# A change to a kernel

A Trainium2 kernel in raw Bass. Each change is traced through the code before it is run; then its result is given, and at the end why.

## The inputs

From the reference program:

~~~python
D_MODEL = 1024
BATCH = 1
SEQ = 256
DEPTH = 2
CHUNK = 64
N_MIXERS = 2
N_CONV_LAYERS = (DEPTH + 1) // 2
N_MLA_LAYERS = DEPTH // 2
CONV_WIDTH = 31
MLA_HEADS = 8
MLA_NOPE = 128
MLA_ROPE = 64
MLA_V = 128
MLA_Q_RANK = 384
MLA_KV_RANK = 256
ROPE_THETA = 10000.0
Q_BLOCK = 128
PEER_HEADS = 8
PEER_N_KEYS = 128
PEER_N_EXPERTS = PEER_N_KEYS * PEER_N_KEYS
PEER_D_QUERY = 256
PEER_TOPK = 16
PEER_TOKEN_BLOCK = 128
LN_EPS = 1e-5
RMS_EPS = 1e-6
DEEPNORM_ALPHA = (2 * DEPTH) ** 0.25
DEEPNORM_BETA = (8 * DEPTH) ** -0.25
kernel_name = 'hybrid_conv_mla_peer_deepnorm'
_drawn_inputs = setup_inputs
def setup_inputs(seed: int = 0) -> dict:
    key = jax.random.key(seed)
    ks = jax.random.split(key, 32)
    f32 = jnp.float32
    D, L, Lc, Lm = D_MODEL, DEPTH, N_CONV_LAYERS, N_MLA_LAYERS
    nrm = lambda k, shape, s: jax.random.normal(k, shape, f32) * s
    gain = lambda k, shape: 1.0 + 0.02 * jax.random.normal(k, shape, f32)
    x = jax.random.normal(ks[0], (BATCH, SEQ, D), f32)
    offsets = jax.random.randint(ks[1], (BATCH, 1), 0, 4096, dtype=jnp.int32)
    positions = offsets + jnp.arange(SEQ, dtype=jnp.int32)[None, :]
    return {
        'x': x,
        'positions': positions,
        'conv_w_in': nrm(ks[2], (Lc, D, 2 * D), D ** -0.5),
        'conv_b_in': nrm(ks[3], (Lc, 2 * D), 0.02),
        'conv_w_dw': nrm(ks[4], (Lc, CONV_WIDTH, D), CONV_WIDTH ** -0.5),
        'conv_b_dw': nrm(ks[5], (Lc, D), 0.02),
        'conv_ln_g': gain(ks[6], (Lc, D)),
        'conv_ln_b': nrm(ks[7], (Lc, D), 0.02),
        'conv_w_out': nrm(ks[8], (Lc, D, D), D ** -0.5 * DEEPNORM_BETA),
        'conv_b_out': nrm(ks[9], (Lc, D), 0.02),
        'mla_w_in': nrm(ks[10], (Lm, D, MLA_Q_RANK + MLA_KV_RANK + MLA_ROPE), D ** -0.5),
        'mla_q_norm': gain(ks[11], (Lm, MLA_Q_RANK)),
        'mla_kv_norm': gain(ks[12], (Lm, MLA_KV_RANK)),
        'mla_w_uq': nrm(ks[13], (Lm, MLA_Q_RANK, MLA_HEADS * (MLA_NOPE + MLA_ROPE)), MLA_Q_RANK ** -0.5),
        'mla_w_uk': nrm(ks[14], (Lm, MLA_KV_RANK, MLA_HEADS * MLA_NOPE), MLA_KV_RANK ** -0.5),
        'mla_w_uv': nrm(ks[15], (Lm, MLA_KV_RANK, MLA_HEADS * MLA_V), MLA_KV_RANK ** -0.5 * DEEPNORM_BETA),
        'mla_w_out': nrm(ks[16], (Lm, MLA_HEADS * MLA_V, D), (MLA_HEADS * MLA_V) ** -0.5 * DEEPNORM_BETA),
        'peer_w_q': nrm(ks[17], (L, D, PEER_HEADS * PEER_D_QUERY), D ** -0.5),
        'peer_sub_keys': nrm(ks[18], (L, 2, PEER_N_KEYS, PEER_D_QUERY // 2), (PEER_D_QUERY // 2) ** -0.5),
        'peer_u': nrm(ks[19], (L, PEER_N_EXPERTS, D), D ** -0.5),
        'peer_v': nrm(ks[20], (L, PEER_N_EXPERTS, D), DEEPNORM_BETA),
        'ln1_g': gain(ks[21], (L, D)),
        'ln1_b': nrm(ks[22], (L, D), 0.02),
        'ln2_g': gain(ks[23], (L, D)),
        'ln2_b': nrm(ks[24], (L, D), 0.02),
    }
def setup_inputs(seed=0):
    import zlib
    import numpy as np
    out = dict(_drawn_inputs(seed))
    spreads = {}
    factors = {'mla_q_norm': 8.0, 'mla_kv_norm': 8.0}
    for name, (base, spread) in spreads.items():
        noise = np.random.default_rng([zlib.crc32(name.encode()), seed]).standard_normal(out[name].shape)
        drawn = base * np.exp(spread * noise) if base else spread * noise
        out[name] = __import__('jax').numpy.asarray(drawn.astype(out[name].dtype))
    for name, factor in factors.items():
        out[name] = (out[name] * factor).astype(out[name].dtype)
    return out
~~~

## The kernel

This version passes the check below. Parts that the changes do not touch are left out, as marked.

~~~python
from contextlib import ExitStack
import concourse.bass as bass
from concourse import mybir
F32 = mybir.dt.float32
F32R = mybir.dt.float32r
F16 = mybir.dt.float16
I32 = mybir.dt.int32
U32 = mybir.dt.uint32
ACT = mybir.ActivationFunctionType
ALU = mybir.AluOpType
AX = mybir.AxisListType
P = 128
D = 1024
T = 256
HALVES = T // P
KD = D // P
# ... lines 17 to 31 left out
GLU_AT = {28: 2, 42: 3, 56: 4, 70: 5, 84: 6, 98: 7}
PRODUCTS = 6
GROUPS = 4
WARM_START, WARM_X, WARM_NORM, WARM_SILU = 10, 4, 16, 7
PER_GROUP = KD // GROUPS
HEADS = 8
NOPE, ROPE = 128, 64
Q_RANK, KV_RANK = 384, 256
KQ, KKV = Q_RANK // P, KV_RANK // P
CHUNK = 64
SCALE = float((NOPE + ROPE) ** -0.5)
MASKED = -1e30
PH = 8
NKEYS = 128
TOPK = 16
HP = 2 * PH
LOWEST = -3.0e38
# ... lines 49 to 57 stand in the diff
BATCH = 8
SETS = ((64, 2), (8, 16))
SIDE = sum(_n for _n, _ in SETS)
DT = T - SIDE
SIDE_ROOM = NKEYS * DT // T
SET_ROWS = [PH * TOPK // _groups for _, _groups in SETS]
SET_ENDS = [sum(SET_ROWS[:_i + 1]) for _i in range(len(SETS))]
SET_AT = [P - sum(_n for _n, _ in SETS[:_i + 1]) for _i in range(len(SETS))]
SIDE_GROUPS = sum(_groups for _, _groups in SETS)
SIDE_ROWS = sum(SET_ROWS)
SIDE_BUFS = 5
MINE = 0 if SET_AT[-1] < 64 else 64 if SET_AT[-1] < 96 else 96
BATCHES = DT // BATCH
PAIR_OF = [_b * (PAIRS - 3) // (BATCHES - 1) for _b in range(BATCHES)]
BATCH_OF = {_pair: _b for _b, _pair in enumerate(PAIR_OF)}
FULL_PAIRS = {2, 4, *PAIR_OF}
MERGED = PAIRS - len(FULL_PAIRS)
# ... lines 75 to 79 left out
SIDE_STEP = (115 - SIDE_GELU_AT - 2) / SIDE_ROWS
SIDE_SUMS_AT = {SIDE_GELU_AT + 2 + int(_d * SIDE_STEP): _d for _d in range(SIDE_ROWS)}
GATE_SCALE = 2.0 ** 15
assert EARLY + 2 * PAIRS == NKEYS - 1 and PAIR_OF[-1] < PAIRS
assert len(BATCH_OF) == BATCHES and len(SIDE_SUMS_AT) == SIDE_ROWS
# ... lines 85 to 95 left out
STREAM = [("conv_in", 2 * KD), ("conv_out", KD), ("wq0", HP), ("u0", NKEYS), ("v0", NKEYS),
          ("mla_in", KQ + KKV + 1), ("mla_out", KD), ("wq1", HP), ("u1", NKEYS), ("v1", NKEYS)]
FIRST, BLOCKS = {}, {}
_g = 0
for _name, _n in STREAM:
    FIRST[_name], BLOCKS[_name] = _g, _n
    _g += _n
def whole(layer, n):
    late = n - EARLY
    return n < EARLY or n == NKEYS - 1 or late // 2 in FULL_PAIRS
# ... lines 106 to 110 left out
LEAD = {"wq0": 4, "mla_in": KQ + KKV + 1, "wq1": 4}
# ... lines 112 to 117 left out
PART = KD // PARTS
# ... lines 119 to 123 left out
M_FREQ = KQ + KKV
MLA_COLS = KQ + KKV + 1
# ... lines 126 to 129 left out
def far(name, n, slot):
    FAR[FIRST[name] + n] = slot
# ... lines 132 to 143 left out
far("v0", NKEYS + 3, V_FAR_LATE)
for _n, _room in enumerate((74, 82, 90, 12, 100)):
    far("mla_out", RING + _n, _room)
for _n, _room in enumerate((112, 120, 0, 20)):
    far("wq1", _n, _room)
OUT_LOWS_POOL = [FIRST["conv_out"] + _n for _n in (1, 2, 3, 4, 5, 7)]
USED_BEFORE, RING_SLOT = {}, {}
_last = {}
for _c in range(_g):
    if _c in FULL:
        continue
    if _c in FAR:
        _home = ("far", FAR[_c])
    else:
        _home = min(range(RING), key=lambda slot: _last.get(slot, slot - RING))
        RING_SLOT[_c] = _home
# ... lines 160 to 174 stand in the diff
for _c in range(_g):
    _slot = min(range(RAW + len(extra_rooms(_c))), key=lambda slot: _last.get(slot, slot - 2 * RAW))
    if _slot in _last:
        BEFORE[_c] = _last[_slot]
    _last[_slot] = _c
    _loads[_slot] = _loads.get(_slot, 0) + 1
    RAW_SLOT[_c], LANDED[_c] = _slot, 16 * _loads[_slot]
    if _c not in FULL:
        _highs += 1
        _lows[_slot] = _lows.get(_slot, 0) + 1
        HIGHS[_c], LOWS[_c] = _highs, _lows[_slot]
SLOTS = 1 + max(RAW_SLOT.values())
def last_high(c):
    n = c - FIRST["v0"] if c < FIRST["mla_in"] else c - FIRST["v1"]
    return min(_g - 1, c + RING + max(0, n - GROW_FROM + 1) // GROW_EVERY)
def a_after(c):
# ... lines 191 to 202 left out
def bank_of(n):
    return (n + RING) % BANKS
def pair_banks(pair):
    first = bank_of(EARLY + 2 * pair)
    return slice(first, first + 2)
def merged_rank(pair):
    return sum(p not in FULL_PAIRS for p in range(pair + 1))
def gated_tokens(pair):
    return BATCH * sum(p <= pair for p in PAIR_OF)
def program(nc, x_rows, x_cols, positions, conv_par, diag, mla_par, ln_par, keys, w_uq, w_uk, w_uv,
            u_rows, blocks, out):
    with ExitStack() as ctx:
        def sb(name, shape, dtype=F32):
            return ctx.enter_context(nc.sbuf_tensor(name, shape, dtype))
        def sem(name):
            return ctx.enter_context(nc.semaphore(name))
# ... lines 219 to 227 stand in the diff
        xT = sb("xT", [P, KD, 2, T], F32R)
        xT_high, xT_low = xT[:, :, 0, :], xT[:, :, 1, :]
        cross = sb("cross", [P, 2, T])
        x = sb("x", [P, HALVES, D])
        aux = sb("aux", [P, 3 * D])
        ident = sb("ident", [P, P])
        ones = sb("ones", [P, P])
        index2 = sb("index2", [P, BATCHES, 2, BATCH, 2], F16)
        gate2 = sb("gate2", [P, BATCHES, 2, BATCH, 2], F16)
        iota16 = sb("iota16", [P, P], F16)
        warm = sb("warm", [P, 4])
        stats = sb("stats", [P, 64])
        mla_p = sb("mla_p", [P, MLA_COLS])
        picks = sb("picks", [P, 2, SIDE_ROWS])
        side_hid = sb("side_hid", [P, SIDE_ROWS])
        columns = sb("columns", [P, KD, DT])
        x_full = yT = columns
        work = ctx.enter_context(nc.psum_tensor("work", [P, 4, 512], F32))
        y = ctx.enter_context(nc.psum_tensor("y", [P, 4, 512], F32))
        def room(slot, width, dtype=None):
            flat = big[:].rearrange("p b t -> p (b t)")[:, slot * T:slot * T + width]
            return flat if dtype is None else flat.bitcast(dtype)
        hid = room(0, NKEYS * DT).rearrange("p (b t) -> p b t", t=DT)
# ... lines 251 to 257 stand in the diff
        xT_in = room(0, KD * T).rearrange("p (k t) -> p k t", k=KD)
        conv_p = room(8, CONV_COLS)
        value_gate = room(52, KD * T).rearrange("p (k t) -> p k t", k=KD)
        padded = room(14, KD * ROW).rearrange("p (k t) -> p k t", k=KD)
        conv = room(24, KD * T).rearrange("p (k t) -> p k t", k=KD)
        rows_n = room(32, HALVES * D).rearrange("p (h n) -> p h n", h=HALVES)
        row_stats = room(10, 64)
        diagonals = room(60, len(PE_CHUNKS) * TAPS * P).rearrange("p (c m) -> p c m", m=TAPS * P)
        products = room(0, PRODUCTS * T).rearrange("p (s t) -> p s t", t=T)
        pool_sums = room(40, 2 * T).rearrange("p (s t) -> p s t", s=2)
        keysT = room(73, 2 * NKEYS).rearrange("p (s n) -> p s n", s=2)
        queryT = room(112, HP * T).rearrange("p (j t) -> p j t", j=HP)
        scores = room(96, HALVES * HP * NKEYS).rearrange("p (j n) -> p j n", n=NKEYS)
        top_v = room(80, HALVES * HP * TOPK)
        cand_v = room(84, HALVES * PH * TOPK)
        cand_i = room(85, HALVES * PH * TOPK, U32)
        in_wide, shift, keep = room(86, T, U32), room(87, T, U32), room(88, T, U32)
        rank1_u, rank2_u = room(89, T, U32), room(93, T, U32)
        top_u = room(90, HALVES * HP * TOPK, U32)
        rest = [room(92, NKEYS), room(95, NKEYS)]
        gate_sum = room(94, HALVES * PH)
# ... lines 279 to 288 stand in the diff
        onehots = aux[:].bitcast(F16).rearrange("p (s q n) -> p s q n", s=2, q=3)
        chosen = aux[:, 16 * P:16 * P + 3 * T].rearrange("p (q t) -> p q t", q=3)
        lead_rows = room(60, HALVES * LEAD_COLS).rearrange("p (h n) -> p h n", h=HALVES)
        lat_rows = room(112, HALVES * 3 * T).rearrange("p (h n) -> p h n", h=HALVES)
        lat_sq = room(124, Q_RANK)
        k_rot = room(123, T).rearrange("p (s t) -> p s t", s=1)
        rms_sum, rms_root, rms_inv = (stats[:, 40 + 4 * n:44 + 4 * n] for n in range(3))
        rms_eps = stats[:, 52:53]
        angle, turns, turns_hi, turns_lo = (aux[:, 2 * D + n * T:2 * D + (n + 1) * T] for n in range(4))
        pos_i = turns_lo.bitcast(I32)
        sinT, cosT = angle, turns
        latent_n = room(118, (KQ + KKV) * T).rearrange("p (k t) -> p k t", t=T)
        k_turned = room(27, T).rearrange("p (s t) -> p s t", s=1)
        mask = room(30, 3 * P)
        queries = room(32, 12 * T).rearrange("p (j t) -> p j t", t=T)
        q_turned = room(44, 4 * T).rearrange("p (j t) -> p j t", t=T)
        turn_tmp = room(7, 4 * T).rearrange("p (j t) -> p j t", t=T)
# ... lines 306 to 310 left out
        uq_w = room(74, 12 * KQ * P).rearrange("p (j k c) -> p j k c", k=KQ, c=P)
        uk_w = room(92, HEADS * KKV * P).rearrange("p (j k c) -> p j k c", k=KKV, c=P)
        uv_w = room(100, KKV * D).rearrange("p (k n) -> p k n", n=D)
# ... lines 314 to 318 left out
        block_used = sem("block_used")
# ... lines 320 to 400 left out
        att_c = sem("attention_probsT")
        att_o = sem("attention_out")
        att_h = sem("attention_out_high")
        att_l = sem("attention_out_low")
        own_picked = sem("side_choice_copied")
        picks_in = [sem(f"side_choice_in_{n}") for n in range(len(SETS))]
        side_x_in = [sem(f"side_tokens_in_{n}") for n in range(len(SETS))]
        side_in = [sem(f"side_rows_in_{n}") for n in range(SIDE_BUFS)]
        side_used = sem("side_rows_used")
        side_gelu = sem("side_hidden_made")
        selector_ok = sem("selector_made")
        columns_done = sem("columns_combined")
        columns_low = sem("columns_low_copied")
        columns_sum = sem("columns_summed")
        side_zero = sem("side_columns_cleared")
        out_ok = sem("output_stored")
        def batches_before(layer):
# ... lines 418 to 424 stand in the diff
            return high[:, RING_SLOT[c], :]
        def low_at(c):
            if c in FAR:
                return far_homes[:, FAR[c] + 4:FAR[c] + 8, :].rearrange("p b t -> p (b t)")
            return low[:, RING_SLOT[c], :]
        def group_bank(h, g):
            bank = ((work[:, 0, :], y[:, 2, :], work[:, 1, :], y[:, 3, :]),
                    (work[:, 2, :], work[:, 0, :], work[:, 3, :], work[:, 1, :]))[h][g]
            return bank[:, 0:PER_GROUP * P].rearrange("p (k t) -> p k t", t=P)
        def row_bank(h, k):
            at = k % PART * P
            if k // PER_GROUP == GROUPS - 1:
                return y[:, 0, (PER_GROUP * h + k % PER_GROUP) * P:][:, 0:P]
            return work[:, 2 * h + k // PART, at:at + P]
        def row_group(h, g):
            if g == GROUPS - 1:
# ... lines 441 to 457 left out
        def _(sp):
            def load(name, c):
# ... lines 460 to 462 left out
                sp.dma_start(raw_at(c), src[c - FIRST[name]]).then_inc(landed[RAW_SLOT[c]], 16)
            for part in range(X_PARTS):
                ks = slice(X_PART * part, X_PART * (part + 1))
                sp.dma_start(xT_in[:, ks, :], x_cols[:, ks, :]).then_inc(xT_in_ok[part], 16)
                if part < 2:
                    cols = slice(part * D // 2, (part + 1) * D // 2)
                    sp.dma_start(raw[:, 0, cols], blocks["conv_in"][0][:, cols]).then_inc(
                        (first_landed, landed[0])[part], 16)
            sp.wait_ge(first_landed, 16)
            for part, ready in ((0, second_landed), (1, landed[1])):
                cols = slice(part * D // 2, (part + 1) * D // 2)
                sp.dma_start(raw[:, 1, cols], blocks["conv_in"][1][:, cols]).then_inc(ready, 16)
            sp.wait_ge(landed[0], 16)
            load("conv_in", 2)
            sp.wait_ge(xT_in_ok[X_PARTS - 1], 16)
            sp.dma_start(conv_p, conv_par).then_inc(conv_par_in, 16)
            sp.wait_ge(first_low, 1)
            for name, _ in STREAM:
                for c in range(max(FIRST[name], RING), end_of[name]):
                    if c in BEFORE:
                        before = BEFORE[c]
                        if before in FULL:
                            sp.wait_ge(block_used, before + 1)
                        else:
# ... lines 487 to 496 stand in the diff
            for part in range(PARTS):
                cols = slice(part * D // PARTS, (part + 1) * D // PARTS)
                sp.wait_ge(x_ready[1], PARTS * (2 * DEPTH - 1) + part + 1)
                sp.dma_start(out[1][:, cols], x[:, 1, cols]).then_inc(out_ok, 16)
            sp.wait_ge(out_ok, 16 * (1 + PARTS))
        def make_low(eng, ops, c):
            if c in FULL:
                return
            eng.wait_ge(high_made, HIGHS[c])
            ops.tensor_tensor(low_at(c), raw_at(c), high_at(c).bitcast(F32),
                              ALU.subtract).then_inc(low_made[RAW_SLOT[c]], 1)
        @block.gpsimd
        def _(pool):
            def low_stage(a, b):
                for c in range(a, b):
                    make_low(pool, nc.gpsimd, c)
# ... lines 513 to 523 left out
            nc.gpsimd.tensor_tensor(low[:, 0, right], raw[:, 0, right], high[:, 0, right].bitcast(F32),
# ... lines 525 to 538 left out
            for layer in range(DEPTH):
# ... lines 540 to 543 left out
                                        ALU.add).then_inc(x_full_ok, 1)
                pool.wait_ge(block_used, end_of[f"wq{layer}"])
                nc.gpsimd.memset(xT[:, :, :, DT:T].bitcast(F32), 0.0).then_inc(side_zero, 1)
                pool.wait_ge(own_picked, layer + 1)
                def fetch_picks(i):
                    n, groups = SETS[i]
                    mine, rows, end_row = slice(SET_AT[i], SET_AT[i] + n), SET_ROWS[i], SET_ENDS[i]
                    for g in range(groups):
                        at = slice(n * g, n * (g + 1))
                        nc.gpsimd.dma_start(picks[at, :, end_row - rows:end_row],
                                            own_picks[mine, :, rows * g:rows * (g + 1)]).then_inc(picks_in[i], 16)
                fetch_picks(0)
                def fetch_tokens(i):
                    n, groups = SETS[i]
                    for g in range(groups):
                        at = slice(n * g, n * (g + 1))
                        nc.gpsimd.dma_start(side_x[i][at], x[SET_AT[i]:SET_AT[i] + n, 1, :]).then_inc(side_x_in[i], 16)
                fetch_tokens(0)
                pool.wait_ge(picks_in[0], 16 * SETS[0][1] * (layer + 1))
                def gather(n):
                    before = 2 * SIDE_ROWS * layer + n
                    if before >= SIDE_BUFS:
                        pool.wait_ge(side_used, before - SIDE_BUFS + 1)
                    rows, at = (u_rows, n) if n < SIDE_ROWS else (v_rows, n - SIDE_ROWS)
                    nc.gpsimd.indirect_dma_start(
                        out=side_rows[before % SIDE_BUFS], out_offset=None, in_=rows,
                        in_offset=bass.IndirectOffsetOnAxis(ap=pick_ids[:, at:at + 1], axis=0),
                        element_offset=layer * NKEYS * NKEYS * D
# ... lines 572 to 578 stand in the diff
                if layer == 0:
                    pool.wait_ge(block_used, end_of["mla_in"])
                    nc.gpsimd.memset(mask, 0.0).then_inc(pool_fill, 1)
                    nc.gpsimd.memset(k_masked, 0.0).then_inc(consts, 1)
                    pool.wait_ge(pool_fill, 2)
                    nc.gpsimd.memset(mask[0:CHUNK, CHUNK:P], MASKED).then_inc(consts, 1)
                    nc.gpsimd.memset(mask[0:CHUNK, 3 * P - CHUNK:3 * P], MASKED).then_inc(consts, 1)
                    low_stage(FIRST["mla_out"] + RING, FIRST["wq1"] + LEAD["wq1"])
        @block.tensor
        def _(pe):
            def wait_low(c):
                if c in FULL:
                    pe.wait_ge(landed[RAW_SLOT[c]], LANDED[c])
                else:
                    pe.wait_ge(low_made[RAW_SLOT[c]], LOWS[c])
            def whole_products(c, out_):
                for k in range(KD):
                    mm = nc.tensor.matmul(out_, raw_at(c)[:, k * P:(k + 1) * P], x_full[:, k, :],
                                          start=(k == 0), stop=(k == KD - 1))
                mm.then_inc(block_used, 1)
            def project_merged(layer, pair):
                first = FIRST[f"u{layer}"]
                c0 = first + EARLY + 2 * pair
                for c in (c0, c0 + 1):
# ... lines 603 to 618 left out
                    mm.then_inc(block_used, 1)
            def project_block(name, c, splits=None):
# ... lines 621 to 658 left out
                mm.then_inc(block_used, 1)
            def project_wide(name, c):
# ... lines 661 to 673 left out
                mm.then_inc(block_used, 1)
# ... lines 675 to 678 left out
            def lead(name, norm, h, blocks, width, out_, turn=False):
                rows = slice(h * P, (h + 1) * P)
                for m in blocks:
# ... lines 682 to 685 left out
                    for n_in in range(D // width):
# ... lines 687 to 690 left out
                        for n, (a, w) in enumerate(((xT_high, w_high), (xT_high, w_low), (xT_low, w_high))):
                            mm = nc.tensor.matmul(out_, a[:, k, rows], w[:, cols],
                                                  start=(k == 0 and n == 0),
                                                  stop=(k == KD - 1 and n == 2))
                    if h == HALVES - 1:
                        mm.then_inc(block_used, 1)
# ... lines 697 to 704 left out
            def combine_block(a_slot, c, start, stop, halves=range(HALVES), sides=range(2)):
                w_high, w_low = high_at(c), low_at(c)
                for h in halves:
                    rows = slice(h * P, (h + 1) * P)
                    for n, (a, v) in enumerate(((xT_high, w_high), (xT_high, w_low), (xT_low, w_high))):
                        for m in sides:
                            mm = nc.tensor.matmul(y[:, 2 * h + m, :], a[:, a_slot, rows],
                                                  v[:, m * 512:(m + 1) * 512],
                                                  start=(start and n == 0), stop=(stop and n == 2))
                if HALVES - 1 in halves and 1 in sides:
                    mm.then_inc(block_used, 1)
                return mm
            def columns_wide(c, slot, k, start):
                nc.tensor.matmul(columns_bank(k), high_at(c)[:, k * P:(k + 1) * P], xT[:, slot, :, 0:DT],
                                 start=start, stop=False)
            def columns_narrow(c, slot, k, stop):
                return nc.tensor.matmul(columns_bank(k)[:, 0, :], low_at(c)[:, k * P:(k + 1) * P],
                                        xT_high[:, slot, 0:DT], start=False, stop=stop)
            def combine_columns(c, slot, chunks, start):
# ... lines 724 to 729 left out
                for k in chunks:
                    columns_wide(c, slot, k, start)
                for k in chunks:
                    mm = columns_narrow(c, slot, k, False)
# ... lines 734 to 740 left out
            def add_sides(m):
                for pick, total in zip(selector, side_sum):
                    nc.tensor.matmul(y[:, 2 + m, :], pick, total[:, m * 512:(m + 1) * 512],
                                     start=False, stop=False)
            def combine_second_half(part, norm, blocks, turn_after, wait_block=None):
                for i, n in enumerate(blocks):
# ... lines 747 to 749 left out
                    if norm % 2 == 1 and i == 0:
                        pe.wait_ge(selector_ok, norm // 2 + 1)
                        pe.wait_ge(side_used, 2 * SIDE_ROWS * (norm // 2 + 1))
# ... lines 753 to 791 left out
            def keep_clock(n):
                for _ in range(n):
# ... lines 794 to 809 left out
            for c, k in enumerate(PE_CHUNKS):
                pe.wait_ge(glu_ok, k + 1)
                pe.wait_ge(diag_in[c], 16 * DIAG_LOADS)
                for w in range(TAPS):
                    mm = nc.tensor.matmul(y[:, c, 0:T], diagonals[:, c, w * P:(w + 1) * P],
                                          padded[:, k, w:w + T], start=(w == 0), stop=(w == TAPS - 1))
                    if c == 1 and w == ROWS_AT:
# ... lines 817 to 819 left out
                        for n in range(SHARED):
                            rows = to_rows(n)
                        rows.then_inc(rows_mm, 1)
# ... lines 823 to 846 left out
            for layer in range(DEPTH):
                if layer == 1:
# ... lines 849 to 857 left out
                    turn_rows(y[:, 0, :], lat_rows[:, 0, LEAD_COLS:], KKV).then_inc(lat_turned, 1)
                    pe.wait_ge(lat_q_ok, 2)
                    pe.wait_ge(w_uq_in, 16 * 3)
                    for j in range(12 + HEADS):
                        if j >= 4:
                            pe.wait_ge(small_ok, j - 3)
                        if j == 2:
                            pe.wait_ge(kv_rows_ok, 2)
                            turn_rows(y[:, 2, :], lat_rows[:, 1, LEAD_COLS:], KKV).then_inc(lat_turned, 1)
# ... lines 867 to 869 left out
                        w, chunks, k0 = (uq_w[:, j], KQ, 0) if j < 12 else (uk_w[:, j - 12], KKV, KQ)
# ... lines 871 to 874 left out
                    def att_scores(h):
                        if h >= 2:
                            pe.wait_ge(att_m, h - 1)
                        for q in range(HALVES):
                            n = (q + 1) * P
                            cols = slice(q * P, q * P + n)
                            rows = slice(q * P, (q + 1) * P)
                            nc.tensor.matmul(work[:, h % 2, cols], queries[:, 4 + h, rows],
                                             keys_n[:, h, 0:n], start=True, stop=False)
                            mm = nc.tensor.matmul(work[:, h % 2, cols], q_turned[:, h // 2, rows],
# ... lines 885 to 912 left out
                    def value_side(h, m):
                        for k in range(KKV):
                            mm = nc.tensor.matmul(y[:, 2 * h + m, :], latent_n[:, KQ + k, h * P:(h + 1) * P],
                                                  uv_w[:, k, m * 512:(m + 1) * 512],
                                                  start=(k == 0), stop=(k == KKV - 1))
# ... lines 918 to 972 left out
                project(f"u{layer}", 1, CHOSEN_AT)
# ... lines 974 to 980 left out
                def spread(b):
                    before = batches_before(layer)
                    pe.wait_ge(hots_ok, before + b + 1)
                    if b >= 2:
                        pe.wait_ge(gated, before + b - 1)
                        pe.wait_ge(placed, before + b - 1)
# ... lines 987 to 995 left out
                project(f"u{layer}", CHOSEN_AT, EARLY)
# ... lines 997 to 1014 left out
                for c in range(first, first + FIRST_COLUMNS):
                    combine_columns(c, (c - first) % KD, range(Y_CHUNKS, KD), c == first).then_inc(block_used, 1)
                last = first + COLUMNS - LAST_COLUMNS
                for c in range(first + FIRST_COLUMNS, last):
                    wait_both(c)
                    combine_columns(c, (c - first) % KD, range(KD), False).then_inc(block_used, 1)
                for c in range(last, first + COLUMNS):
                    wait_both(c)
                for k in range(KD):
                    for c in range(last, first + COLUMNS):
                        columns_wide(c, (c - first) % KD, k, False)
                    for c in range(last, first + COLUMNS):
                        mm = columns_narrow(c, (c - first) % KD, k, c == first + COLUMNS - 1)
                        if k == KD - 1 and c < first + COLUMNS - 1:
                            mm.then_inc(block_used, 1)
                    if k < KD - 1:
                        mm.then_inc(columns_done, 1)
                mm.then_inc(block_used, 1)
                combine_tail(end_of[v] - TAIL, 2 * layer + 1, wait_both)
        @block.scalar
        def _(act):
# ... lines 1036 to 1039 left out
            def make_high(c):
# ... lines 1041 to 1045 left out
                if c in USED_BEFORE:
                    act.wait_ge(block_used, USED_BEFORE[c])
# ... lines 1048 to 1051 left out
            def project(name, empty, first=0):
                g0 = FIRST[name]
                for c in range(g0 + first, end_of[name]):
                    act.wait_ge(block_used, c + 1)
                    highs_to(c + RING)
                    empty(c - g0, work[:, c % RING, 0:T])
            def ln_rows(n, rows=None):
                for r in rows or range(LN_ROWS[n]):
# ... lines 1060 to 1092 left out
            A(high[:, 0, left], raw[:, 0, left], ACT.Copy).then_inc(first_high, 1)
            round_x(1)
            act.wait_ge(landed[0], 16)
            A(high[:, 0, right], raw[:, 0, right], ACT.Copy).then_inc(high_made, 1)
# ... lines 1097 to 1100 left out
            A(high[:, 1, left], raw[:, 1, left], ACT.Copy).then_inc(second_high, 1)
            act.wait_ge(landed[1], 16)
            A(high[:, 1, right], raw[:, 1, right], ACT.Copy).then_inc(high_made, 1)
# ... lines 1104 to 1112 left out
            for t in range(2 * KD):
# ... lines 1114 to 1116 left out
                act.wait_ge(block_used, t + 1)
# ... lines 1118 to 1166 left out
            for layer in range(DEPTH):
                if layer == 1:
# ... lines 1169 to 1184 left out
                    act.wait_ge(block_used, g0 + 4)
# ... lines 1186 to 1188 left out
                    act.wait_ge(block_used, end_of["mla_in"])
# ... lines 1190 to 1232 left out
                for h in range(HALVES):
                    if h == 0:
                        act.wait_ge(lead_mm, (1, 4)[layer])
                    else:
                        act.wait_ge(block_used, full)
                    A(lead_rows[:, h, :], y[:, 2 * h, :], ACT.Copy).then_inc(lead_copied, 1)
                for h in range(HALVES):
# ... lines 1240 to 1242 left out
                    if h == 0:
                        act.wait_ge(block_used, full + 1)
                        highs_to(full + RING)
                for c in range(full, end_of[wq]):
                    n = c - full
                    act.wait_ge(block_used, c + 1)
# ... lines 1249 to 1259 left out
                def gelu_pair(pair):
                    n, here = EARLY + 2 * pair, gated_tokens(pair)
# ... lines 1262 to 1273 left out
                for n in range(EARLY):
# ... lines 1275 to 1278 left out
                    if n + 1 < EARLY:
                        act.wait_ge(block_used, u0 + n + 2)
                    if n >= EARLY - 4:
                        highs_to(u0 + n + 4)
                act.wait_ge(chosen_ok, layer + 1)
                act.wait_ge(block_used, u0 + EARLY + 1)
                def place(b):
                    done = EARLY + 2 * PAIR_OF[b]
# ... lines 1287 to 1289 left out
                for pair in range(PAIRS):
                    n = u0 + EARLY + 2 * pair
                    act.wait_ge(block_used, n + 2)
# ... lines 1293 to 1313 left out
                act.wait_ge(block_used, u0 + NKEYS)
# ... lines 1315 to 1323 left out
                for c in range(v0, end - TAIL):
# ... lines 1325 to 1329 left out
                    if c == v0 + SIDE_GELU_AT:
                        act.wait_ge(side_used, SIDE_ROWS * (2 * layer + 1))
                        A(side_hid[:], side_hid[:], ACT.Gelu).then_inc(side_gelu, 1)
                    if c == end - TAIL - LAST_COLUMNS:
                        for k in range(KD):
                            if k < KD - 1:
                                act.wait_ge(columns_done, (KD - 1) * layer + k + 1)
                            else:
                                act.wait_ge(block_used, end - TAIL)
                            A(yT[:, k, :], columns_bank(k)[:, 1, :], ACT.Copy).then_inc(columns_low, 1)
                    act.wait_ge(block_used, c + 1)
# ... lines 1341 to 1354 left out
        def _(dve):
# ... lines 1356 to 1369 left out
            def layer_norm(n, h, end, bias_in=False, left=False):
# ... lines 1371 to 1397 left out
                else:
                    dve.wait_ge(block_used, end)
# ... lines 1400 to 1422 left out
            def select(layer):
                dve.wait_ge(score_ok, 8 * (layer + 1))
                def top16(lanes, values, indices):
                    best = [values[:, j * TOPK:(j + 1) * TOPK] for j, _, _ in lanes]
                    place = [indices[:, j * TOPK:(j + 1) * TOPK] for j, _, _ in lanes]
                    for (_, row, _), top in zip(lanes, best):
                        step_before(V.max(top[:, 0:8], row))
                    for (_, row, rest), top, at in zip(lanes, best, place):
                        V.max_index(at[:, 0:8], top[:, 0:8], row)
                        step_before(V.match_replace(rest, top[:, 0:8], row, LOWEST))
                    for (_, _, rest), top in zip(lanes, best):
                        step_before(V.max(top[:, 8:16], rest))
                    for (_, _, rest), top, at in zip(lanes, best, place):
# ... lines 1436 to 1439 left out
                tv = top_v.rearrange("p (j s k) -> p j s k", s=2, k=TOPK)
                rows = HALVES * PH
                dve.wait_ge(v_step, count[0])
                for a, b, at, high_ in ((0, TALL, 0, TOPK), (TALL, TOPK, TALL * TOPK, WIDE)):
                    shape = [P, rows, b - a, high_]
# ... lines 1445 to 1449 left out
                for j in range(0, rows, 2):
# ... lines 1451 to 1453 left out
                cv = cand_v.rearrange("p (j k) -> p j k", k=TOPK)
                shape = [P, rows, TOPK]
# ... lines 1456 to 1460 left out
                step(V.tensor_scalar(keep, in_wide, float(WIDE - TOPK), TOPK - 1.0,
# ... lines 1462 to 1465 left out
                V.scalar_tensor_tensor(rank2[:, 0], in_wide.unsqueeze(2).to_broadcast(twice),
                                       float(TALL - TALL * TOPK // WIDE),
                                       rank1_u.unsqueeze(2).to_broadcast(twice), ALU.mult, ALU.add)
                step(V.tensor_copy(rank2[:, 1], rank2_u.unsqueeze(2).to_broadcast(twice)))
                pairs = [P, T, TOPK // 2, 2]
                halved = lambda ap: ap.rearrange("p k (i d) -> p k i d", d=2)
                for side in range(2):
                    step_before(V.tensor_tensor(
                        halved(match[:, side]), rank2[:, side].unsqueeze(2).to_broadcast(pairs),
                        halved(iota16[:, 0:TOPK].unsqueeze(1).to_broadcast([P, T, TOPK])), ALU.is_equal))
                ids = ids16.rearrange("p (j s i) -> p j s i", s=2, i=TOPK)
                full = [P, rows, TOPK, TOPK]
                for side in range(2):
                    step_before(V.tensor_tensor(
                        picked[:, side].rearrange("p (j k) i -> p j k i", k=TOPK),
                        match[:, side].rearrange("p (j k) i -> p j k i", k=TOPK),
                        ids[:, :, side, :].unsqueeze(2).to_broadcast(full), ALU.mult))
                for n, (dst, src) in enumerate(((by8, picked), (by4, by8), (by2, by4))):
# ... lines 1484 to 1493 left out
                V.tensor_tensor(chosen[:, 2, :].rearrange("p (j k) -> p j k", k=TOPK), cv,
# ... lines 1495 to 1499 left out
            def make_onehots(layer, b):
                q, before = b % 2, batches_before(layer)
                if b >= 2:
                    dve.wait_ge(spread_ok, before + b - 1)
# ... lines 1504 to 1517 left out
            def gate(layer, b):
                before = batches_before(layer)
                done = EARLY + 2 * PAIR_OF[b]
                dve.wait_ge(placed, before + b + 1)
                dve.wait_ge(emptied, PROJECTED[f"u{layer}"] + done)
                here = hid[:, 0:done, b * BATCH:(b + 1) * BATCH]
                V.scalar_tensor_tensor(here, spread_gates(b)[:, 0:done, :], 1.0 / GATE_SCALE, here,
                                       ALU.mult, ALU.mult).then_inc(gated, 1)
            def add_cross(layer, pair):
                dve.wait_ge(cross_ok, MERGED * layer + merged_rank(pair))
                sums = work[:, pair_banks(pair), 0:DT]
                V.tensor_tensor(sums, sums, cross[:, :, 0:DT], ALU.add).then_inc(sum_ok, 1)
            def late(layer, pair):
                n, here = EARLY + 2 * pair, gated_tokens(pair)
                dve.wait_ge(late_ok, (PAIRS + 1) * layer + pair + 1)
                dve.wait_ge(placed, batches_before(layer) + here // BATCH)
                V.tensor_tensor(hid[:, n:n + 2, 0:here], work[:, pair_banks(pair), 0:here],
                                hid[:, n:n + 2, 0:here], ALU.mult).then_inc(emptied, 2)
            def late_last(layer):
                n = NKEYS - 1
                dve.wait_ge(late_ok, (PAIRS + 1) * (layer + 1))
                dve.wait_ge(placed, batches_before(layer + 1))
                V.tensor_tensor(hid[:, n, :], work[:, bank_of(n), 0:DT], hid[:, n, :],
                                ALU.mult).then_inc(emptied, 1)
            def rows_of(n):
                dve.wait_ge(side_in[n % SIDE_BUFS], 16 * (n // SIDE_BUFS + 1))
                return side_rows[n % SIDE_BUFS]
            def side_dot(layer, d):
                rows = rows_of(2 * SIDE_ROWS * layer + d)
                if d == 0 or d in SET_ENDS:
                    dve.wait_ge(side_x_in[set_of(d)], 16 * SETS[set_of(d)][1] * (layer + 1))
                V.scalar_tensor_tensor(rows, rows, 1.0, side_x[set_of(d)], ALU.mult, ALU.mult,
                                       accum_out=side_hid[:, d:d + 1]).then_inc(side_used, 1)
            def gate_blocks(layer):
                u0 = FIRST[f"u{layer}"]
                dve.wait_ge(chosen_ok, layer + 1)
                mine = slice(MINE, P)
                V.scalar_tensor_tensor(own_picks[mine, 0, :].bitcast(I32), chosen[mine, 0, P:T], float(NKEYS),
                                       chosen[mine, 1, P:T], ALU.mult, ALU.add)
                V.tensor_copy(own_picks[mine, 1, :], chosen[mine, 2, P:T]).then_inc(own_picked, 1)
                low_stage(u0 + EARLY, u0 + EARLY + 2)
                dve.wait_ge(chosen_mm, layer + 1)
                twice = [P, BATCHES, BATCH, 2]
                def by_batch(ap):
                    return ap.rearrange("p (b t) -> p b t", t=BATCH).unsqueeze(3).to_broadcast(twice)
                step(V.tensor_scalar(gate_scaled[:, 0:DT], y[:, 1, 0:DT], GATE_SCALE, None, ALU.mult))
                V.tensor_copy(gate2[:, :, 1], by_batch(gate_scaled[:, 0:DT]))
                for s in range(2):
                    step(V.tensor_copy(index2[:, :, s], by_batch(y[:, 0, s * T:s * T + DT])))
# ... lines 1567 to 1571 left out
                low_stage(u0 + EARLY + 2, u0 + EARLY + 4)
                for pair in range(PAIRS):
                    n, b = EARLY + 2 * pair, BATCH_OF.get(pair)
# ... lines 1575 to 1596 left out
                                ALU.subtract).then_inc(a_low, 1)
            def combine(layer):
                v0, end = FIRST[f"v{layer}"], end_of[f"v{layer}"]
                for n in range(1, RING):
                    a_lo(layer, n)
                late_last(layer)
                make_low(dve, V, v0 + RING - 1)
                done = v0 + RING
                before = 2 * SIDE_ROWS * layer
                for i, (n, groups) in enumerate(SETS):
                    step(V.memset(selector[i], 0.0))
                    last = V.tensor_reduce(selector[i][:, SET_AT[i]:SET_AT[i] + n],
                                           ident[:].rearrange("p (g t) -> p t g", t=n), AX.X, ALU.add)
                last.then_inc(selector_ok, 1)
                def side_weighted(d):
                    n, total = before + SIDE_ROWS + d, side_sum[set_of(d)]
                    weight = side_hid[:, d:d + 1]
                    if d == 0:
                        dve.wait_ge(side_gelu, layer + 1)
                        step(V.tensor_tensor(side_hid[:], side_hid[:], picks[:, 1, :], ALU.mult))
                    rows = rows_of(n)
                    dve.wait_ge(side_used, n)
                    if d == 0 or d in SET_ENDS:
                        V.tensor_scalar(total, rows, weight, None, ALU.mult).then_inc(side_used, 1)
                    else:
                        V.scalar_tensor_tensor(total, rows, weight, total, ALU.mult,
                                               ALU.add).then_inc(side_used, 1)
                for c in range(v0, end - TAIL):
                    if c - v0 in SIDE_DOTS_AT:
                        side_dot(layer, SIDE_DOTS_AT[c - v0])
                    if c - v0 in SIDE_SUMS_AT:
                        side_weighted(SIDE_SUMS_AT[c - v0])
                    if layer == 0 and c - v0 + RING in ANGLES_AT:
                        angles(ANGLES_AT.index(c - v0 + RING))
                    if c == end - TAIL - LAST_COLUMNS:
                        for k in range(KD):
                            dve.wait_ge(columns_low, KD * layer + k + 1)
                            V.tensor_tensor(yT[:, k, :], columns_bank(k)[:, 0, :], yT[:, k, :],
                                            ALU.add).then_inc(columns_sum, 1)
                    for next_block in a_after(c):
                        a_lo(layer, next_block - v0)
# ... lines 1638 to 1669 left out
            for part in range(X_PARTS):
# ... lines 1671 to 1674 left out
                if part == 0:
                    dve.wait_ge(first_high, 1)
                    V.tensor_tensor(low[:, 0, left], raw[:, 0, left], high[:, 0, left].bitcast(F32),
# ... lines 1678 to 1680 left out
            V.tensor_tensor(low[:, 1, left], raw[:, 1, left], high[:, 1, left].bitcast(F32),
                            ALU.subtract).then_inc(second_low, 1)
            dve.wait_ge(high_made, 2)
            V.tensor_tensor(low[:, 1, right], raw[:, 1, right], high[:, 1, right].bitcast(F32),
# ... lines 1685 to 1722 left out
            for _ in range(AHEAD):
# ... lines 1724 to 1751 left out
            for h in range(HALVES):
                for g in (0, 2, 3):
                    rows, n = (work[:, 2 * h, :], PART) if g == 0 else (row_group(h, g), PER_GROUP)
                    cols = slice(PER_GROUP * g * P, (PER_GROUP * g + n) * P)
                    last = V.tensor_scalar(rows_n[:, h, cols], rows,
# ... lines 1757 to 1780 left out
            for layer in range(DEPTH):
                if layer == 1:
# ... lines 1783 to 1795 left out
                    def place_queries(h):
                        dve.wait_ge(lat_turned, h + 1)
                        V.tensor_copy(k_rot[:, 0, h * P:(h + 1) * P], work[:, h, Q_RANK:LEAD_COLS])
                        place(latent_n, work[:, h, :], 0, KQ, h).then_inc(lat_q_ok, 1)
                    def place_keys(h):
                        dve.wait_ge(lat_turned, HALVES + h + 1)
                        place(latent_n, y[:, 2 * h, :], KQ, KKV, h).then_inc(lat_kv_ok, 1)
# ... lines 1803 to 1823 left out
                    for q in range(4):
                        rows = slice(32 * q, 32 * (q + 1))
                        last = V.tensor_copy(k_masked[rows, q % 2, :], k_turned[rows, 0, :])
# ... lines 1827 to 1902 left out
def _two_pi_parts():
    import math
    parts, rest = [6.28125], 2 * math.pi - 6.28125
    for _ in range(2):
# ... lines 1907 to 1911 left out
def kernel(x, positions, conv_w_in, conv_b_in, conv_w_dw, conv_b_dw, conv_ln_g, conv_ln_b,
# ... lines 1913 to 1928 left out
    def moving(w):
        n = w.shape[1]
        rows = w.reshape(KD, P, n).transpose(1, 0, 2).reshape(P, KD * n // D, D)
        return rows.transpose(1, 0, 2)
# ... lines 1933 to 1957 left out
    w_uq = uq.reshape(12, KQ, P, P).transpose(2, 0, 1, 3)
    w_uk = arr["mla_w_uk"][0].reshape(KKV, P, HEADS, P).transpose(1, 2, 0, 3)
    w_uv = arr["mla_w_uv"][0].reshape(KKV, P, D).transpose(1, 0, 2)
# ... lines 1961 to 2000 left out
~~~

## The check

Each version is built for the chip and then run in the instruction-level simulator with its race detector on. The run must end, and the outputs must be finite and agree with the reference within bounds. A version can fail by a data race, a semaphore race, a deadlock, NaN or inf, wrong values, a read of memory that it has not written, or a refusal by the build. The simulator fills memory that was never written with NaN and refuses most reads of bytes that still belong to an earlier tile. The race detector takes semaphore waits and drains, with what follows from them, as order. Queue order serves between TensorE's matmuls and transposes, except in the row-tile case below; on another engine it does not order a compute instruction's write after an earlier compute instruction's read, whatever the distance. It also counts as data races, when nothing orders them, two engines on one PSUM bank and 32-partition quadrant, reads included; two matmuls from different row tiles of one tiling mode into one bank and quadrant; and two Pool instructions in which different Q7 cores both read or both write the same 16 partitions, the cores being counted from each operand's start partition. A wait on an engine's compute instruction covers its earlier compute instructions. Most reads of SBUF or PSUM bytes last written under another tensor's name are refused, padding included.

## Change 1, to the kernel above

~~~diff
--- before.py
+++ after.py
@@ -49,9 +49,9 @@
 RING = 3
 RAW = 4
 BANKS = 4
-EARLY = 33
+EARLY = 35
 PAIRS = (NKEYS - 1 - EARLY) // 2
-CHOSEN_AT = 30
+CHOSEN_AT = 32
 EXP_AT = 24
 TALL, WIDE = 4, 4
 CANDS = TALL * TOPK + (TOPK - TALL) * WIDE
@@ -160,15 +160,12 @@
     if _home in _last and (_c not in FAR or _last[_home] >= _c - 2 * (len(V_FAR) + RING)):
         USED_BEFORE[_c] = _last[_home] + 1
     _last[_home] = _c
-EXTRA_EARLY, EXTRA_LATE = (64, 68), (120, 124)
-EXTRA_FROM, EXTRA_LATE_FROM, EXTRA_TO = 4, EARLY + 6, (NKEYS + KQ + KKV + 1, NKEYS)
+EXTRA = (120, 124)
+EXTRA_FROM, EXTRA_TO = 4, (NKEYS + KQ + KKV + 1, NKEYS)
 def extra_rooms(c):
     for layer in range(DEPTH):
-        n = c - FIRST[f"u{layer}"]
-        if EXTRA_FROM <= n < EARLY:
-            return EXTRA_EARLY
-        if EXTRA_LATE_FROM <= n < NKEYS or 0 <= c - FIRST[f"v{layer}"] < EXTRA_TO[layer]:
-            return EXTRA_LATE
+        if FIRST[f"u{layer}"] + EXTRA_FROM <= c < FIRST[f"v{layer}"] + EXTRA_TO[layer]:
+            return EXTRA
     return ()
 RAW_SLOT, BEFORE, LANDED, HIGHS, LOWS = {}, {}, {}, {}, {}
 _last, _loads, _lows, _highs = {}, {}, {}, 0
@@ -219,9 +216,7 @@
         big_at = -(-nc.sbuf_base // 32) * 32
         big = sb("big", [P, NKEYS, T])
         far_homes = nc.alloc_sbuf_tensor_at("far_homes", [P, NKEYS, T], F32R, offset=big_at)
-        extra_raw = {rooms: nc.alloc_sbuf_tensor_at(f"raw_{rooms[0]}", [P, len(rooms), D], F32,
-                                                    offset=big_at + 4 * T * rooms[0])
-                     for rooms in (EXTRA_EARLY, EXTRA_LATE)}
+        extra_raw = nc.alloc_sbuf_tensor_at("extra_raw", [P, len(EXTRA), D], F32, offset=big_at + 4 * T * EXTRA[0])
         raw = sb("raw", [P, RAW, D])
         high = sb("high", [P, RING, D], F32R)
         low = sb("low", [P, RING, D], F32R)
@@ -251,7 +246,7 @@
         side_x = [room(SIDE_ROOM + 4 * n, D) for n in range(len(SETS))]
         side_sum = side_x
         side_rows = [room(SIDE_ROOM + 4 * (len(SETS) + n), D) for n in range(SIDE_BUFS)]
-        own_picks = room(127, 2 * P).rearrange("p (s k) -> p s k", s=2)
+        own_picks = room(SIDE_ROOM + 4 * (len(SETS) + SIDE_BUFS) - 1, 2 * P).rearrange("p (s k) -> p s k", s=2)
         pick_ids = picks[:, 0, :].bitcast(I32)
         selector = [cross[:, 0, n * P:(n + 1) * P] for n in range(len(SETS))]
         iota = room(126, P)
@@ -279,10 +274,10 @@
         gate_inv = room(94, T)[:, P:P + HALVES * PH]
         gate_scaled = room(90, T)
         cands = room(112, HALVES * PH * CANDS).rearrange("p (j c) -> p j c", c=CANDS)
-        rank2 = room(119, 2 * T, F16).rearrange("p (s k d) -> p s k d", s=2, d=2)
+        rank2 = room(42, 2 * T, F16).rearrange("p (s k d) -> p s k d", s=2, d=2)
         ids16 = room(82, T, F16)
         match = room(96, 16 * T, F16).rearrange("p (s k i) -> p s k i", s=2, i=TOPK)
-        picked = room(112, 16 * T, F16).rearrange("p (s k i) -> p s k i", s=2, i=TOPK)
+        picked = room(44, 16 * T, F16).rearrange("p (s k i) -> p s k i", s=2, i=TOPK)
         by8 = room(96, 8 * T, F16).rearrange("p (s k i) -> p s k i", s=2, i=8)
         by4 = room(104, 4 * T, F16).rearrange("p (s k i) -> p s k i", s=2, i=4)
         by2 = room(108, 2 * T, F16).rearrange("p (s k i) -> p s k i", s=2, i=2)
@@ -418,7 +413,7 @@
             return layer * BATCHES
         def raw_at(c):
             slot = RAW_SLOT[c]
-            return raw[:, slot, :] if slot < RAW else extra_raw[extra_rooms(c)][:, slot - RAW, :]
+            return raw[:, slot, :] if slot < RAW else extra_raw[:, slot - RAW, :]
         def high_at(c):
             if c in FAR:
                 return far_homes[:, FAR[c]:FAR[c] + 4, :].rearrange("p b t -> p (b t)")
@@ -487,10 +482,7 @@
                             sp.wait_ge(high_made, HIGHS[before])
                             sp.wait_ge(low_made[RAW_SLOT[before]], LOWS[before])
                     if name[0] == "u" and c == FIRST[name] + EXTRA_FROM:
-                        sp.wait_ge(block_used, FIRST[name])
-                    if name[0] == "u" and c == FIRST[name] + EXTRA_LATE_FROM:
-                        for taken, (_, groups) in zip(picks_in, SETS):
-                            sp.wait_ge(taken, 16 * groups * (int(name[1]) + 1))
+                        sp.wait_ge(block_used, FIRST[name] + 2)
                     load(name, c)
             sp.wait_ge(x_ready[0], 2 * DEPTH)
             sp.dma_start(out[0], x[:, 0, :]).then_inc(out_ok, 16)
@@ -572,7 +564,7 @@
                     ).then_inc(side_in[before % SIDE_BUFS], 16)
                 for n in range(2 * SIDE_ROWS):
                     gather(n)
-                    if n == SIDE_BUFS - 1:
+                    if n == SIDE_BUFS - 2:
                         fetch_picks(1)
                         fetch_tokens(1)
                         pool.wait_ge(picks_in[1], 16 * SETS[1][1] * (layer + 1))
~~~

### Trace

1. The hunks, in order.
 - `EARLY` goes from 33 to 35 and `CHOSEN_AT` from 30 to 32. These move `PAIRS`, `PAIR_OF`, `FULL_PAIRS` and the PSUM bank of each pair.
 - `EXTRA` replaces two room pairs. Spare raw slots lie in rooms 120 and 124 from u block 4 until well into v.
 - `extra_raw` becomes one tensor at room 120, [P, 2, D].
 - `own_picks` moves from room 127 to room `SIDE_ROOM + 4 * (len(SETS) + SIDE_BUFS) - 1`.
 - `rank2` moves from 119 to 42, and `picked` from 112 to 44.
 - `raw_at` indexes the single tensor.
 - The SP queue waits `FIRST[name] + 2` once and loses its waits on `picks_in`.
 - The Pool queue fetches set 1 after gather 3 instead of gather 4.

2. Block counts. `PAIRS` = (127 - 35)//2 = 46, and 35 + 92 = 127, so the first assert holds. DT = 256 - 72 = 184 and BATCHES = 23. `PAIR_OF[b]` = b*43//22, which is 0, 1, 3, 5 at the start and 43 at b = 22. All are distinct, and 43 < 46. `bank_of(35)` = 38 % 4 = 2, so pair 0 takes banks 2 to 3. Pair 1 starts at block 37, bank 0, and pair 45 at block 125, 128 % 4 = 0. No slice crosses bank 4. Some neighbours of these constants, such as the Activation engine's handling of EXP_AT, are left out.

3. `rank2` and `picked`. `rank2` is 512 floats, rooms 42 and 43. `picked` is 4096 floats, rooms 44 to 59. Could `hid` reach them during selection? The chosen tokens are turned after about 32 blocks, and 35 blocks of `hid` occupy 35*184 = 6440 floats, just over 25 rooms. Room 42 begins at 10752. The later pairs begin only after the Activation queue's `act.wait_ge(chosen_ok, layer + 1)`, so the columns that would overlap come after selection. Both names are views of `big`, written by the vector engine in `select` before they are read there.

4. Extra raw slots. Each is D = 1024 floats, four rooms, so 120 to 123 and 124 to 127. `queryT` takes 16 rooms from 112, through 127, and feeds the scores. May a load land on queries still being read? SP now waits for u blocks 0 and 1 through `sp.wait_ge(block_used, FIRST[name] + 2)`. Block 1 is issued by `project(f"u{layer}", 1, CHOSEN_AT)`, and matmuls complete in program order by the Trainium skill's TensorE page. The score matmuls themselves are in left-out lines, so their place ahead of that project call is not shown. `cands` is 16*112 = 1792 floats, rooms 112 to 118, and stays below 120. `rank2` and `picked` have left 119 to 127, as this change needs.

5. Removed waits on `picks_in`. They guarded extra raw loads over room 127, where `own_picks` stood. SIDE_ROOM = 128*184/256 = 92, so `own_picks` now starts at 92 + 28 - 1 = room 119 and is 256 floats, exactly that room. Room 120 is outside it, so the raw loads no longer need those waits.

6. What else holds room 119? `side_rows[n]` is `room(SIDE_ROOM + 4 * (len(SETS) + n), D)`: rooms 100, 104, 108, 112 and 116. Buffer 4 covers 116 to 119. So `own_picks` is the last quarter of `side_rows[4]`. The question is whether every read of `own_picks` finishes before a gather into buffer 4.

7. Layer 0, by hand. SET_ROWS = [128//2, 128//16] = [64, 8], so SIDE_ROWS = 72. Pool waits `own_picked` >= 1, runs `fetch_picks(0)`, and waits `picks_in[0]` >= 32. Gathers 0, 1, 2 and 3 have `before` = 0 to 3 and fill buffers 0 to 3, rooms 100 to 115. At n = 3, `if n == SIDE_BUFS - 2:` runs `fetch_picks(1)`, and Pool waits `picks_in[1]` >= 256. Only then does gather 4 write buffer 4. Layer 0 is ordered, and the move from `- 1` to `- 2` exists for this.

8. Layer 1, by hand. `before = 2 * SIDE_ROWS * layer + n` starts at 144. 144 % 5 = 4. The ring does not restart at buffer 0, because 144 is not a multiple of 5. Gather 0 of layer 1 therefore targets `side_rows[4]`, all 128 partitions, rooms 116 to 119. Gathers 1, 2 and 3 take buffers 0, 1 and 2. Only after gather 3 does Pool issue `fetch_picks(1)`, whose source is `own_picks[mine, :, ...]` with `mine` = partitions 56 to 63 (SET_AT[1] = 128 - 72 = 56).

9. Does anything order gather 144's write against that read? Gather 0 waits `side_used` >= 140, and gather 3, `before` = 147, waits `side_used` >= 143. Both concern rows of layer 0. The row of gather 144 would be consumed at `side_used` = 145, which is not waited for before the fetch. Gather 144 increments `side_in[4]`, and the printed Pool lines up to the fetch contain no wait on it. The DMA page of the Trainium skill says that two DMAs through one engine or queue are not ordered and that a reader needs the first DMA's completion semaphore. The wait on `picks_in[0]` covers only set 0's copies, which read partitions from 64 up. So gather 144 writes partitions 56 to 63 of room 119 with nothing ordering it against the sixteen reads of `fetch_picks(1)`: a data race in layer 1 on every schedule.

10. Consequences beyond the report. If the gather lands first, set 1's choices are lost: float rows of `u_rows` would be taken as int32 indices through `pick_ids` in gathers 64 to 71. That could produce out-of-range indices or wrong weights, but both follow from the same unordered pair and come later.

11. Other accesses to room 119. The vector engine writes `own_picks` in `gate_blocks` from partition MINE = 0 (SET_AT[-1] = 56 < 64). In layer 1 the last reader of buffer 4 in layer 0 is row 139, finished before the PE's `pe.wait_ge(side_used, 2 * SIDE_ROWS * (norm // 2 + 1))`; the following norm and selection depend on that. `cands` ends at room 118, so it does not meet room 119, and the earlier `queryT` reads precede `scores` and thus `chosen`. No second fault appears here.

12. Weighing. The relocations in steps 3 to 5 fit what is printed. The overlap of `own_picks` with `side_rows[4]` is safe in layer 0 and fails in layer 1, where the buffer index starts at 4. The gather's write and the later set 1 fetch's read are both DMAs without a completion wait between them, so an ordering detector should report a data race first. Corrupted indices are a lesser possibility for the first report.

Verdict before the run: it fails with a data race (chance of passing: 4 in 100).

### Result

The version failed with a data race.

~~~text
RaceCondition: Single-core race (core 0)
READ(big) without proper synchronization with prior op WRITE(big) that updates side_rows_in_4 to 464, but this READ only waited on side_rows_in_4 >= 448. Both are SDMA packets (numbered per (queue, engine) ring, over the whole run, in the order their producers registered them): prior is packets on SWDGE queue 0 (qPoolDynamic) engines 0,1,2,3,4,5,6,7,8,9,10,11,12,13,14,15 (#184 on engine 0); current is packets on SWDGE queue 0 (qPoolDynamic) engines 0,1,2,3,4,5,6,7 (#188 on engine 0): the two DMAs spray these bytes over their engines differently (or the simulator does not know which engine move [cut]
Prior Instruction I-2383 :  PL DMACopy out=[dt.float32@big_set+29696:[[32768, 128], [1, 1024]]] in=[dt.float32@u_rows_set:[[1024, 32768], [1, 1024]], dt.int32@picks_set:[[144, 128], [1, 1]], R[Pool_last_index_2381]] queue=qPoolDynamic mode=Copy oob_is_err=True cce_op=AluOpType.bypass single_packet=False ant_dge_precooked=False  update:S[side_rows_in_4]+=16
Current Instruction I-2396 :  PL DMACopy out=[dt.float32@picks_set+64:[[144, 8], [72, 2], [1, 8]]] in=[dt.float32@big_set+1865472:[[32768, 8], [128, 2], [1, 8]]] queue=qPoolDynamic mode=Copy oob_is_err=True cce_op=AluOpType.bypass single_packet=False ant_dge_precooked=False  update:S[side_choice_in_1]+=16
~~~

## Trying a fix

Step 9 found this fault. I-2383 is gather 144, layer 1's first, writing `side_rows[4]` (offset 29696 is room 116) and raising `side_rows_in_4` to 464; I-2396 is a `fetch_picks(1)` copy reading partitions 56 to 63 of room 119. Its wait covered only 448. Set 1's copies must finish before any gather.

~~~diff
--- before.py
+++ after.py
@@ -552,5 +552,8 @@
                         nc.gpsimd.dma_start(side_x[i][at], x[SET_AT[i]:SET_AT[i] + n, 1, :]).then_inc(side_x_in[i], 16)
                 fetch_tokens(0)
+                fetch_picks(1)
+                fetch_tokens(1)
                 pool.wait_ge(picks_in[0], 16 * SETS[0][1] * (layer + 1))
+                pool.wait_ge(picks_in[1], 16 * SETS[1][1] * (layer + 1))
                 def gather(n):
                     before = 2 * SIDE_ROWS * layer + n
@@ -565,8 +568,4 @@
                 for n in range(2 * SIDE_ROWS):
                     gather(n)
-                    if n == SIDE_BUFS - 2:
-                        fetch_picks(1)
-                        fetch_tokens(1)
-                        pool.wait_ge(picks_in[1], 16 * SETS[1][1] * (layer + 1))
                 if layer == 0:
                     pool.wait_ge(block_used, end_of["mla_in"])
~~~

Both `picks_in` waits now precede the first gather of each layer, so every read of `own_picks` has completed whichever buffer that gather takes. The counts stay 32 and 256 per layer. The earlier `fetch_tokens(1)` writes rooms 96 to 99, whose printed selection uses precede `own_picked`. The remaining risk is a hidden clash over rooms 42 to 59 or 120 to 127, whose neighbouring lines are partly left out; it weighs less than the closed fault. Chance of passing: 84 in 100.

The patched version passed the check.

The pass bears out the cause under this check; the patched version was not run on a chip. The patch cures the fault and keeps every relocation. It gives up overlap in layer 0, where gathers 0 to 3 now also wait for set 1's copies. "Set 1's copies must finish before any gather" is too broad: they must finish before the first gather into `side_rows[4]`, which in layer 0 is gather 4.

## Why change 1 failed

The deciding rule is on the DMA page of the Trainium skill: a DMA's read of bytes that an earlier DMA through the same queue writes is not ordered after that write without a wait on the first one's completion semaphore. Such a wait alone would be no cure here, since gather 144 would then always overwrite set 1's choices first; the copies have to come before that gather. In the passing kernel the same ring was harmless because `own_picks` stood in room 127, outside the ring's rooms 100 to 119. A chip is harmed: set 1's choices can be overwritten before they are copied.

The trace in hindsight. The verdict before the run was right. Steps 8 and 9 decided it, and they hold: "The ring does not restart at buffer 0".

Step 1's "until well into v" is too short by the printed code: `EXTRA_TO` carries the spare slots through all 128 v blocks, and in layer 0 through the six mla_in blocks after them. Nothing in the verdict rests on it. Step 10 is incomplete: `at` is `n - SIDE_ROWS` for the v rows, so set 1's choices also index gathers 136 to 143 of a layer, not only 64 to 71 (not run).

Step 4 rested on left-out lines for the score matmuls, and step 11's ordering of the `queryT` reads also rests on them. The patched version leaves those relocations untouched and passes, which is some evidence for them under this check.

To carry over. When a buffer is moved onto one slot of a rotating ring and safety depends on copying it out before that slot's first use, compute the starting slot for every layer: a per-layer count that is not a multiple of the ring shifts it.
